# A change to a kernel

A Trainium2 kernel in raw Bass. Each change is traced through the code before it is run; then its result is given, and at the end why.

## The inputs

From the reference program:

~~~python
D_MODEL = 1024
BATCH = 1
SEQ = 2048
DEPTH = 1
D_CONV = D_MODEL
CONV_WIDTH = 3
HEAD_DIM = 64
N_HEADS = D_MODEL // HEAD_DIM
N_KV_HEADS = 2
GROUP = N_HEADS // N_KV_HEADS
D_ATTN = N_HEADS * HEAD_DIM
D_KV = N_KV_HEADS * HEAD_DIM
WINDOW = 128
BLOCK = WINDOW
ROPE_THETA = 10000.0
RMS_EPS = 1e-6
SPLITS = (D_CONV, D_CONV, D_CONV, D_CONV, D_ATTN, D_KV, D_KV, D_ATTN, D_MODEL, D_MODEL)
D_IN = int(sum(SPLITS))
SPLIT_IDX = [int(s) for s in np.cumsum(SPLITS)[:-1]]
kernel_name = "hybrid_shortconv_swa_sink_gated_merge"
_drawn_inputs = setup_inputs
def setup_inputs(seed: int = 0) -> dict:
    key = jax.random.key(seed)
    ks = jax.random.split(key, 10)
    f32 = jnp.float32
    x = jax.random.normal(ks[0], (BATCH, SEQ, D_MODEL), f32)
    g_pre = 1.0 + 0.05 * jax.random.normal(ks[1], (DEPTH, D_MODEL), f32)
    g_post = 1.0 + 0.05 * jax.random.normal(ks[2], (DEPTH, D_MODEL), f32)
    w_in = jax.random.normal(ks[3], (DEPTH, D_MODEL, D_IN), f32) * D_MODEL ** -0.5
    w_conv = jax.random.normal(ks[4], (DEPTH, CONV_WIDTH, D_CONV), f32) * CONV_WIDTH ** -0.5
    sinks = 0.5 * jax.random.normal(ks[5], (DEPTH, N_HEADS), f32)
    w_proj_conv = jax.random.normal(ks[6], (DEPTH, D_CONV, D_MODEL), f32) * D_CONV ** -0.5
    w_proj_attn = jax.random.normal(ks[7], (DEPTH, D_ATTN, D_MODEL), f32) * D_ATTN ** -0.5
    w_out = jax.random.normal(ks[8], (DEPTH, D_MODEL, D_MODEL), f32) * D_MODEL ** -0.5
    return {"x": x, "g_pre": g_pre, "g_post": g_post, "w_in": w_in, "w_conv": w_conv,
            "sinks": sinks, "w_proj_conv": w_proj_conv, "w_proj_attn": w_proj_attn, "w_out": w_out}
def setup_inputs(seed=0):
    import zlib
    import numpy as np
    out = dict(_drawn_inputs(seed))
    spreads = {}
    factors = {'sinks': 8.0}
    for name, (base, spread) in spreads.items():
        noise = np.random.default_rng([zlib.crc32(name.encode()), seed]).standard_normal(out[name].shape)
        drawn = base * np.exp(spread * noise) if base else spread * noise
        out[name] = __import__('jax').numpy.asarray(drawn.astype(out[name].dtype))
    for name, factor in factors.items():
        out[name] = (out[name] * factor).astype(out[name].dtype)
    return out
~~~

## The kernel

This version passes the check below. Parts that the changes do not touch are left out, as marked.

~~~python
from contextlib import ExitStack
import numpy as np
import concourse.bass as bass
from concourse import mybir
F32 = mybir.dt.float32
F32R = mybir.dt.float32r
ACT = mybir.ActivationFunctionType
ALU = mybir.AluOpType
P = 128
SEQ, D = 2048, 1024
KT = D // P
T = 512
NQ = SEQ // T
TT = T // P
HEADS, HD, KVH = 16, 64, 2
UNIT_HEADS = 4
GROUPS = HEADS // UNIT_HEADS
# ... lines 18 to 24 stand in the diff
def build(nc, x, wjobs, g_pre, g_post, w_conv, sinks, tables, masks, out):
    ctx = ExitStack()
    with ctx:
# ... lines 28 to 31 left out
        def sem(name):
            return ctx.enter_context(nc.semaphore(name))
# ... lines 34 to 36 left out
        m_hi = sbuf("m_hi", [P, KT, T], F32R)
        m_lo = sbuf("m_lo", [P, KT, T], F32R)
        za = sbuf("za", [P, KT, T])
        gates = sbuf("gates", [P, 2 * KT, T])
        ga, gb = gates[:, 0:KT, :], gates[:, KT:2 * KT, :]
# ... lines 42 to 49 left out
        ident = sbuf("ident", [P, P])
        gpre = sbuf("gpre", [P, D])
        taps = sbuf("taps", [P, KT, 3])
        sink = sbuf("sink", [P, HEADS])
        halo = sbuf("halo", [P, KT, 2])
# ... lines 55 to 62 left out
        mean = sbuf("mean", [P, 2 * TT])
        msq = sbuf("msq", [P, 2 * TT])
        rstd = sbuf("rstd", [P, 2 * TT])
# ... lines 66 to 71 stand in the diff
        c_u = work[:, 3 * T:4 * T + 2]
        xs = gpost = work[:, 0:D]
        v_raw = gb[:, 0, :]
        rot = [gb[:, 1 + i, :] for i in range(2)]
        qr = [gb[:, (3, 6)[i], :] for i in range(2)]
        silu_tmp = [gb[:, 4 + i, :] for i in range(2)]
# ... lines 78 to 83 stand in the diff
        s_ps = psum("s_ps", [P, UNIT_HEADS, 2 * P])
        t_ps = psum("t_ps", [P, KT, P])
        o_ps = psum("o_ps", [P, UNIT_HEADS, P])
        v_ps = psum("v_ps", [P, TT, KVH, HD])
# ... lines 88 to 93 stand in the diff
        w_loaded = [sem(f"w_loaded{i}") for i in range(2)]
        w_hi_ready = sem("w_hi_ready")
# ... lines 96 to 102 stand in the diff
        x_rstd = sem("x_rstd")
        x_normed = sem("x_normed")
        h_transposed = sem("h_transposed")
# ... lines 106 to 109 left out
        rot_ready = sem("rot_ready")
        rot_scaled = sem("rot_scaled")
        roped = sem("roped")
        rope_hi = sem("rope_hi")
        rope_lo = sem("rope_lo")
# ... lines 115 to 117 left out
        gate_sig = sem("gate_sig")
# ... lines 119 to 135 left out
        halo_in = sem("halo_in")
        tap_done = sem("tap_done")
        z_sig = sem("z_sig")
        ua_mixed = sem("ua_mixed")
        ua_hi_ready = sem("ua_hi_ready")
        ua_ready = sem("ua_ready")
# ... lines 142 to 145 left out
        tail_loaded = sem("tail_loaded")
        y_transposed = sem("y_transposed")
        y_mean = sem("y_mean")
        y_msq = sem("y_msq")
        y_rstd = sem("y_rstd")
# ... lines 151 to 177 stand in the diff
            sp.dma_start(sink[:, :], sinks.broadcast_to([P, HEADS])).then_inc(consts_loaded, 16)
            def load_pair(q, pair, nxt):
                for k in range(2):
                    sp.wait_ge(w_lo_ready, done(q, pair, k))
                    sp.dma_start(w_raw[:, k, :], wjobs[2 * nxt + k]).then_inc(w_loaded[k], 16)
            def loads(q, first, end):
                with sp.Fori(first, end) as pair:
                    load_pair(q, pair, pair + 1)
            def load_rope(q):
# ... lines 187 to 192 stand in the diff
                    with sp.Fori(0, TT) as t:
                        load_pair(q, YA + 2 * t, YA + 2 * t + 1)
                        sp.wait_ge(ua_ready, KT * (q + 1))
                        sp.wait_ge(h_transposed, TT * (q + 1) + t)
                        sp.dma_start(xs, x[bass.ds((q + 1) * T + t * P, P), :]).then_inc(xs_loaded, 16)
                        load_pair(q, YA + 2 * t + 1, YA + 2 * t + 2)
                    load_pair(q, Y, Y + 1)
                sp.wait_ge(m_ready, KT * (q + 1))
                if not last:
                    sp.wait_ge(h_transposed, TT * (q + 2))
                sp.dma_start(x_last, x[bass.ds(q * T, T), :].rearrange("(t p) d -> p t d", p=P)).then_inc(tail_loaded, 16)
# ... lines 204 to 211 stand in the diff
                quarter(q, False)
# ... lines 213 to 222 stand in the diff
                        pe.wait_ge(w_lo_ready, done(q, pair, k) - 1 + kt // (KT // 2))
                    if kt == KT - 1 and tiles is not None:
                        pe.wait_ge(tiles, per_quarter * (q + 1))
                    for n, (w, moving) in enumerate(((w_lo[k], hi), (w_hi[k], lo), (w_hi[k], hi))):
                        ins = nc.tensor.matmul(gemm[k][:, :], w[:, kt, :], moving[:, kt, :],
                                               start=kt == 0 and n == 0, stop=kt == KT - 1 and n == 2)
                    if kt % (KT // 2) == KT // 2 - 1:
                        ins.then_inc(half_job, 1)
            def jobs(q, first, end, *operand):
                with pe.Fori(first, end) as pair:
                    for k in range(2):
                        job(q, pair, k, *operand)
            h, m = (h_hi, h_lo), (m_hi, m_lo)
            ub = (qu[:, 0:HEADS:2, :], qu[:, 1:HEADS:2, :])
            def transpose_h(ready, src, dst, read=0):
                pe.wait_ge(x_normed, ready)
                if read:
                    pe.wait_ge(h_ready, read)
                for c in range(KT):
                    ins = nc.tensor.transpose(dst[:, c, :], src[:, c * P:(c + 1) * P], ident[:, :])
# ... lines 243 to 249 stand in the diff
                    for part in (1, 0):
                        ins = nc.tensor.matmul(s_ps[:, head, :], qu[:, UNIT_HEADS * g + head, b * P:(b + 1) * P],
                                               kk[:, g // 2, part, b * P:(b + 2) * P], start=part == 1, stop=part == 0)
                ins.then_inc(scores_ready, 1)
            def transpose_p(q, u):
                pe.wait_ge(probs_ready, unit(q, u))
                for part in range(2):
                    for head in range(UNIT_HEADS):
                        ins = nc.tensor.transpose(t_ps[:, UNIT_HEADS * part + head, :],
                                                  prob[u % 2][:, head, part * P:(part + 1) * P], ident[:, :])
                ins.then_inc(pt_ready, 1)
            def values(q, u):
# ... lines 262 to 267 left out
                for n in range(4):
                    part, pt = n // 2, (pt_lo, pt_hi)[n % 2][u % 2]
# ... lines 270 to 295 stand in the diff
                    else:
                        with pe.Fori(0, TT // 2) as i:
                            job(q, first + 2 * i, 0, *operand)
                            job(q, first + 2 * i, 1, *operand)
                            job(q, first + 2 * i + 1, 0, *operand)
# ... lines 301 to 319 stand in the diff
        @block.scalar
        def _(act):
            def copy(dst, src):
                return nc.scalar.activation(dst, src, ACT.Copy)
            def rotate(q, pair, k):
                act.wait_ge(half_job, done(q, pair, k))
                for a in range(4):
                    b = a ^ 1
                    ins = copy(rot[k][32 * b:32 * b + 32, :], gemm[k][32 * a:32 * a + 32, :])
                ins.then_inc(rot_ready, 1)
            def q_hi(q, n, k, head):
                act.wait_ge(roped, q * ROPED + n + 1)
                copy(qu[0:HD, head, :], qr[k][0:HD, :])
                copy(qu[HD:P, head + 1, :], qr[k][HD:P, :]).then_inc(rope_hi, 1)
            def exps(q, u, k):
                act.wait_ge(negmax_ready, unit(q, u))
                for head in range(UNIT_HEADS):
                    nc.scalar.activation(prob[k][:, head, :], prob[k][:, head, :], ACT.Exp,
                                         bias=negmax[:, k, head:head + 1], accum_out=rowsum[:, k, head:head + 1])
                nc.scalar.activation(sinkd[:, k, :], sinkd[:, k, :], ACT.Exp).then_inc(exp_done, 1)
            def split_p(q, u, k):
                act.wait_ge(pt_ready, unit(q, u))
                copy(pt_hi[k], t_flat.rearrange("p (a n) -> p a n", a=2)).then_inc(pt_hi_ready, 1)
            def move_o(q, u):
                act.wait_ge(o_ready, unit(q, u))
                copy(otmp[0:HD, :, :], o_ps[HD:P, 0:UNIT_HEADS:2, :])
                copy(otmp[HD:P, :, :], o_ps[0:HD, 1:UNIT_HEADS:2, :]).then_inc(o_moved, 1)
            def ub_hi(q, u, b, g):
                act.wait_ge(ub_gated, unit(q, u))
                copy(qu[:, UNIT_HEADS * g:UNIT_HEADS * (g + 1):2, bass.ds(b * P, P)], att[:, :, :])\
                    .then_inc(ub_hi_ready, 1)
            def merge_sigmoid(row):
                nc.scalar.activation(gates[:, row, :], gates[:, row, :], ACT.Sigmoid).then_inc(merge_sig, 1)
            def yb_hi(q, tile):
                act.wait_ge(merged, q * KT + tile + 1)
                act.wait_ge(half_job, done(q, YB, 0))
                copy(m_hi[:, tile, :], gb[:, tile, :]).then_inc(m_hi_ready, 1)
            def input_squares(n):
                act.wait_ge(xs_loaded, 16 * (n - TT + 1))
                act.wait_ge(h_ready, n)
                nc.scalar.activation(t_flat, xs, ACT.Square, scale=D ** -0.5, accum_out=mean[:, 0:1]).then_inc(x_mean, 1)
# ... lines 361 to 367 stand in the diff
                for g in range(KVH):
                    for half in range(2):
                        ins = copy(kk[HD * half:HD * (half + 1), g, 0, P:P + T], qr[0][HD * g:HD * (g + 1), :])
# ... lines 371 to 419 stand in the diff
                            merge_sigmoid(row + tile)
                            if evac:
                                yb_hi(q, tile)
                    else:
                        with act.Fori(0, TT // 2) as i:
                            n = TT * (q + 1) + (first - YA) // 2 + i
                            for k in range(4):
# ... lines 427 to 431 left out
                                if k == 2:
                                    input_hi(n, (first - YA) // 2 + i, t_ps[:, :, :])
                with act.Fori(0, KT // 2) as i:
# ... lines 435 to 454 stand in the diff
        @block.vector
        def _(dve):
            def mult(dst, a, b):
                return nc.vector.tensor_tensor(dst, a, b, ALU.mult)
            def minus(dst, a, b):
                return nc.vector.tensor_tensor(dst, a, b, ALU.subtract)
            def split_weights(loads, k):
                dve.wait_ge(w_loaded[k], 16 * loads)
                for half in range(2):
                    lo, hi = half * KT // 2, (half + 1) * KT // 2
# ... lines 465 to 467 left out
            def next_weights(q, pair, k):
                dve.wait_ge(half_job, done(q, pair, k))
                split_weights(freed(q, pair) + 1, k)
            def add_rope(q, pair, k, n):
                dve.wait_ge(rot_ready, q * ROPED + n + 1)
                mult(qr[k], gemm[k][:, :], rope[:, 0, :]).then_inc(bank_free[k], 1)
            def finish_rope(q, pair, k, n):
                dve.wait_ge(rot_scaled, q * ROPED + n + 1)
                dve.wait_ge(bank_free[k], freed(q, pair))
                nc.vector.tensor_add(qr[k], qr[k], rot[k]).then_inc(roped, 1)
            def q_lo(q, n, k, head):
                dve.wait_ge(rope_hi, q * ROPED + n + 1)
                minus(qu[HD:P, head, :], qr[k][0:HD, :], f32(qu[0:HD, head, :]))
                minus(qu[0:HD, head + 1, :], qr[k][HD:P, :], f32(qu[HD:P, head + 1, :])).then_inc(rope_lo, 1)
# ... lines 482 to 497 left out
            def denominators(q, u, k):
                dve.wait_ge(exp_done, unit(q, u))
                nc.vector.tensor_add(denom[:, k, :], rowsum[:, k, :], sinkd[:, k, :]).then_inc(denom_ready, 1)
                dve.wait_ge(denom_ready, unit(q, u))
                nc.vector.reciprocal(rden[:, k, :], denom[:, k, :]).then_inc(rden_ready, 1)
            def split_p(q, u, k):
                dve.wait_ge(pt_hi_ready, unit(q, u))
                minus(pt_lo[k], t_flat.rearrange("p (a n) -> p a n", a=2), f32(pt_hi[k])).then_inc(pt_lo_ready, 1)
# ... lines 506 to 514 left out
            def ub_lo(q, u, b, g):
                dve.wait_ge(ub_hi_ready, unit(q, u))
                row, cols = UNIT_HEADS * g, bass.ds(b * P, P)
                minus(qu[:, row + 1:row + UNIT_HEADS:2, cols], att[:, :, :], f32(qu[:, row:row + UNIT_HEADS:2, cols]))\
                    .then_inc(ub_ready, 1)
# ... lines 520 to 523 left out
            def input_lo(n, t, src):
                dve.wait_ge(h_hi_ready, n + 1)
                minus(h_lo[:, :, bass.ds(t * P, P)], src, f32(h_hi[:, :, bass.ds(t * P, P)])).then_inc(h_ready, 1)
            def merge_a(q, pair, k, tile):
                next_weights(q, pair, k)
                dve.wait_ge(merge_sig, 2 * KT * q + tile + 1)
                mult(ga[:, tile, :], gemm[k][:, :], ga[:, tile, :]).then_inc(bank_free[k], 1)
            def merge_b(q, pair, k, tile):
                next_weights(q, pair, k)
                dve.wait_ge(merge_sig, 2 * KT * q + KT + tile + 1)
                mult(gb[:, tile, :], gemm[k][:, :], gb[:, tile, :]).then_inc(bank_free[k], 1)
                dve.wait_ge(bank_free[k], freed(q, pair))
# ... lines 536 to 542 stand in the diff
                dve.wait_ge(rope_loaded, 16 * (q + 1))
                add_rope(q, KV, 0, 0)
                finish_rope(q, KV, 0, 0)
                next_weights(q, KV, 1)
                dve.wait_ge(rope_hi, q * ROPED + 1)
                for g in range(KVH):
                    own = slice(HD * g, HD * (g + 1))
                    for half in range(2):
# ... lines 551 to 631 stand in the diff
                            for k in range(2):
                                merge(q, first + i, k, 2 * i + k)
# ... lines 634 to 642 left out
                if last:
                    with dve.Fori(Y, PAIRS - 1) as pair:
                        for k in range(2):
                            next_weights(q, pair, k)
                else:
# ... lines 648 to 671 stand in the diff
        @block.gpsimd
        def _(pool):
            def split_weights(before, k):
                for half in range(2):
                    lo, hi = half * KT // 2, (half + 1) * KT // 2
                    pool.wait_ge(w_hi_ready, before + half + 1)
                    nc.gpsimd.tensor_tensor(w_lo[k][:, lo:hi, :],
                                            w_raw[:, k, lo * P:hi * P].rearrange("p (c n) -> p c n", n=P),
                                            f32(w_hi[k][:, lo:hi, :]), ALU.subtract).then_inc(w_lo_ready, 1)
            def next_weights(q, pair, k):
                split_weights(done(q, pair, k) + 2, k)
            def next_pairs(q, first, end):
                with pool.Fori(first, end) as pair:
                    for k in range(2):
                        next_weights(q, pair, k)
            def scale_rot(q, n, k):
                pool.wait_ge(rot_ready, q * ROPED + n + 1)
                nc.gpsimd.tensor_tensor(rot[k], rot[k], rope[:, 1, :], ALU.mult).then_inc(rot_scaled, 1)
            def normalise(q, u, k):
                pool.wait_ge(rden_ready, unit(q, u))
                nc.gpsimd.tensor_tensor(prob[k], prob[k],
                                        rden[:, k, :].unsqueeze(2).broadcast_to([P, UNIT_HEADS, 2 * P]),
                                        ALU.mult).then_inc(probs_ready, 1)
            def inverse_root(column, n, mean_sem, msq_sem, rstd_sem):
                cols = slice(column, column + 1)
                pool.wait_ge(mean_sem, n + 1)
# ... lines 698 to 726 stand in the diff
                    with pool.Fori(0, TT) as t:
                        next_weights(q, YA + 2 * t, 0)
                        inverse_root(0, TT * (q + 1) + t, x_mean, x_msq, x_rstd)
                        next_weights(q, YA + 2 * t, 1)
# ... lines 731 to 736 stand in the diff
            nc.gpsimd.memset(root_consts[:, 1:2], EPS).then_inc(root_consts_set, 1)
            pool.wait_ge(root_consts_set, 1)
            for t in range(TT):
# ... lines 740 to 745 stand in the diff
def weight_tiles(w_in, w_proj_conv, w_proj_attn, w_out):
# ... lines 747 to 753 stand in the diff
    w = np.concatenate(cols, axis=1)
    return np.ascontiguousarray(w.reshape(KT, P, JOBS, P).transpose(2, 1, 0, 3).reshape(JOBS, P, D))
# ... lines 756 to 785 left out
~~~

## The check

Each version is built for the chip and then run in the instruction-level simulator with its race detector on. The run must end, and the outputs must be finite and agree with the reference within bounds. A version can fail by a data race, a semaphore race, a deadlock, NaN or inf, wrong values, a read of memory that it has not written, or a refusal by the build. The simulator fills memory that was never written with NaN and refuses most reads of bytes that still belong to an earlier tile.

## Change 1, to the kernel above

~~~diff
--- before.py
+++ after.py
@@ -18,7 +18,7 @@
 UNITS = TT * GROUPS
 EPS = 1e-6
 MASKED = -1e30
-KV, ZA, Q, GATES, CONV, YA, YB, Y, PAIRS = 0, 1, 5, 9, 17, 33, 37, 41, 45
+KV, Q, ZA, GATES, CONV, YA, YB, Y, PAIRS = 0, 1, 5, 9, 17, 33, 37, 41, 45
 JOBS = 2 * PAIRS
 LEAD = 2
 ROPED = 1 + HEADS // 2
@@ -66,6 +66,8 @@
         root_consts = sbuf("root_consts", [P, 2])
         carrier = sbuf("carrier", [P, 1])
         work = sbuf("work", [P, 4 * T + 2])
+        def f32(ap):
+            return ap.bitcast(F32)
         prob = [work[:, i * 2 * T:(i + 1) * 2 * T].rearrange("p (h k) -> p h k", h=UNIT_HEADS)
                 for i in range(2)]
         c_in, c_y, c_gate = (work[:, i * T:(i + 1) * T] for i in range(3))
@@ -78,6 +80,8 @@
         def token_rows(tensor):
             return tensor.rearrange("p (t a) n -> p t (a n)", t=TT)
         x_first, x_last, y_out = token_rows(za[:, :, :]), token_rows(ga), token_rows(gb)
+        y_squares = m_lo[:, 0:2, :].rearrange("p a n -> p (a n)")
+        y_scaled_row = work[:, D:2 * D]
         pt_hi = [m_hi[:, 2 * i:2 * i + 2, :] for i in range(2)]
         pt_lo = [m_lo[:, 2 * i:2 * i + 2, :] for i in range(2)]
         gemm = [psum(f"gemm{i}", [P, T]) for i in range(2)]
@@ -88,6 +92,7 @@
         s_flat = s_ps[:, :, :].rearrange("p h k -> p (h k)")
         t_flat = t_ps[:, :, :].rearrange("p h k -> p (h k)")
         s_tiles = s_flat.rearrange("p (t k) -> p t k", k=P)
+        gain_loaded = sem("gain_loaded")
         consts_loaded = sem("consts_loaded")
         kv_zeroed = sem("kv_zeroed")
         root_consts_set = sem("root_consts_set")
@@ -96,7 +101,7 @@
         w_lo_ready = sem("w_lo_ready")
         half_job = sem("half_job")
         bank_free = [sem(f"bank_free{i}") for i in range(2)]
-        x_first_loaded = sem("x_first_loaded")
+        x_first_loaded = [sem(f"x_first_loaded{t}") for t in range(TT)]
         xs_loaded = sem("xs_loaded")
         x_mean = sem("x_mean")
         x_msq = sem("x_msq")
@@ -151,27 +156,30 @@
         y_scaled = sem("y_scaled")
         y_summed = sem("y_summed")
         out_stored = sem("out_stored")
-        N_CONSTS = 6 * 16
-        def f32(ap):
-            return ap.bitcast(F32)
+        N_CONSTS = 4 * 16
         def done(q, pair, k):
             return q * 2 * JOBS + pair * 4 + 2 * k + 2
         def freed(q, pair):
             return q * PAIRS + pair + 1
         def unit(q, u):
             return q * UNITS + u + 1
-        def slots(i):
+        def slots():
+            return ((s, s % 2) for s in range(-LEAD, 0))
+        def steps(i):
             last = isinstance(i, int)
-            for k in range(GROUPS):
-                yield k, not (last and k + 2 >= GROUPS), not (last and k + 1 >= GROUPS)
+            for g in range(GROUPS):
+                yield (g, GATES + 2 * i + (g + LEAD) // 2, not (last and g + LEAD >= GROUPS),
+                       not (last and g + 1 >= GROUPS))
         block = ctx.enter_context(nc.Block())
         @block.sync
         def _(sp):
-            sp.dma_start(x_first, x[0:T, :].rearrange("(t p) d -> p t d", p=P)).then_inc(x_first_loaded, 16)
+            for t in range(TT):
+                sp.dma_start(x_first[:, t, :], x[t * P:(t + 1) * P, :]).then_inc(x_first_loaded[t], 16)
+                if t == 0:
+                    sp.dma_start(gpre[:, :], g_pre.broadcast_to([P, D])).then_inc(gain_loaded, 16)
+                    sp.dma_start(ident[:, :], masks[:, 0:P]).then_inc(gain_loaded, 16)
             for k in range(2):
                 sp.dma_start(w_raw[:, k, :], wjobs[k]).then_inc(w_loaded[k], 16)
-            sp.dma_start(gpre[:, :], g_pre.broadcast_to([P, D])).then_inc(consts_loaded, 16)
-            sp.dma_start(ident[:, :], masks[:, 0:P]).then_inc(consts_loaded, 16)
             sp.dma_start(band[:, :, :], masks[:, P:3 * P].rearrange("p (a k) -> p a k", a=2)).then_inc(consts_loaded, 16)
             sp.dma_start(mask[:, :, :], masks[:, 3 * P:5 * P].rearrange("p (a k) -> p a k", a=2)).then_inc(consts_loaded, 16)
             sp.dma_start(taps[:, :, :], w_conv).then_inc(consts_loaded, 16)
@@ -187,6 +195,9 @@
                 sp.dma_start(rope[:, :, :], tables[q].rearrange("p (a t) -> p a t", a=2)).then_inc(rope_loaded, 16)
             def quarter(q, last):
                 loads(q, 0, YA)
+                if not last:
+                    sp.wait_ge(roped, (q + 1) * ROPED)
+                    load_rope(q + 1)
                 if last:
                     loads(q, YA, Y + 1)
                 else:
@@ -204,8 +215,6 @@
                 sp.dma_start(gpost, g_post.broadcast_to([P, D])).then_inc(tail_loaded, 16)
                 loads(q, Y + 1, PAIRS - 1)
                 if not last:
-                    sp.wait_ge(roped, (q + 1) * ROPED)
-                    load_rope(q + 1)
                     load_pair(q, PAIRS - 1, 0)
             load_rope(0)
             with sp.Fori(0, NQ - 1) as q:
@@ -213,10 +222,10 @@
             quarter(NQ - 1, True)
         @block.tensor
         def _(pe):
-            def job(q, pair, k, hi, lo, tiles=None, per_quarter=KT):
+            def job(q, pair, k, hi, lo, tiles=None, per_quarter=KT, first=False):
                 if tiles is not None:
                     pe.wait_ge(tiles, per_quarter * (q + 1) - 1)
-                if not isinstance(pair, int) or pair > KV:
+                if not first:
                     pe.wait_ge(bank_free[k], freed(q, pair) - 1)
                 for kt in range(KT):
                     if kt % (KT // 2) == 0:
@@ -243,7 +252,8 @@
                 ins.then_inc(h_transposed, 1)
             def scores(q, u):
                 b, g = divmod(u, GROUPS)
-                pe.wait_ge(rope_lo, q * ROPED + min(2 * g + 3, ROPED) if b == 0 else (q + 1) * ROPED)
+                if u == 0:
+                    pe.wait_ge(rope_lo, (q + 1) * ROPED)
                 if u > 0:
                     pe.wait_ge(scores_used, unit(q, u) - 1)
                 for head in range(UNIT_HEADS):
@@ -270,26 +280,39 @@
                     ins = nc.tensor.matmul(o_ps[:, :, :].rearrange("p h t -> p (h t)"), vv[:, b + part, g // 2, :],
                                            pt[:, part, :], start=n == 0, stop=n == 3)
                 ins.then_inc(o_ready, 1)
-            def quarter(q, last):
+            def transpose_y(n, t, dst):
+                for c in range(KT):
+                    ins = nc.tensor.transpose(dst[:, c, :], za[:, c, t * P:(t + 1) * P], ident[:, :])
+                ins.then_inc(y_transposed, 1)
+            def head(q, before):
                 pe.wait_ge(h_ready, TT * (q + 1))
-                job(q, KV, 0, *h)
-                job(q, KV, 1, *h)
-                jobs(q, ZA, ZA + 1, *h)
+                for k in range(2):
+                    job(q, KV, k, *h, first=before is None)
+                if before is None:
+                    jobs(q, Q, ZA, *h)
+                else:
+                    for t in range(TT):
+                        job(q, Q + t, 0, *h)
+                        if t > 0:
+                            pe.wait_ge(y_scaled, before * TT + t)
+                        transpose_y(before * TT + t, t, t_ps)
+                        job(q, Q + t, 1, *h)
                 pe.wait_ge(bank_free[1], freed(q, KV))
                 for b in range(TT):
                     ins = nc.tensor.transpose(v_ps[:, b, :, :].rearrange("p g d -> p (g d)"),
                                               v_raw[:, b * P:(b + 1) * P], ident[:, :])
                 ins.then_inc(v_transposed, 1)
-                jobs(q, ZA + 1, GATES - 1, *h)
+            def quarter(q, last):
+                jobs(q, ZA, GATES, *h)
                 for s in range(-LEAD, UNITS):
-                    if s + 2 < UNITS:
-                        scores(q, s + 2)
+                    if s + LEAD < UNITS:
+                        scores(q, s + LEAD)
+                    if s >= 0:
+                        values(q, s)
                     if 0 <= s + 1 < UNITS:
                         transpose_p(q, s + 1)
-                    if s >= 0:
-                        values(q, s)
-                    job(q, GATES + s // 2, s % 2, *h)
-                jobs(q, CONV, YA, *h)
+                    job(q, GATES + (s + LEAD) // 2, s % 2, *h)
+                jobs(q, CONV + 1, YA, *h)
                 for first, operand in ((YA, (*m, ua_ready)), (YB, (*ub, ub_ready, UNITS))):
                     if last:
                         jobs(q, first, first + KT // 2, *operand)
@@ -301,19 +324,19 @@
                             transpose_h(TT * (q + 1) + (first - YA) // 2 + i + 1, xs, t_ps)
                             job(q, first + 2 * i + 1, 1, *operand)
                 jobs(q, Y, PAIRS, *m, m_ready)
+                if not last:
+                    head(q + 1, q)
+                    return
+                for k in range(2):
+                    pe.wait_ge(bank_free[k], freed(q, PAIRS - 1))
                 for t in range(TT):
-                    if t == 0:
-                        for k in range(2):
-                            pe.wait_ge(bank_free[k], freed(q, PAIRS - 1))
                     if t >= 2:
                         pe.wait_ge(y_scaled, q * TT + t - 1)
-                    for c in range(KT):
-                        ins = nc.tensor.transpose((s_tiles, t_ps)[t % 2][:, c, :], za[:, c, t * P:(t + 1) * P],
-                                                  ident[:, :])
-                    ins.then_inc(y_transposed, 1)
-            pe.wait_ge(consts_loaded, N_CONSTS)
+                    transpose_y(q * TT + t, t, (s_tiles, t_ps)[t % 2])
+            pe.wait_ge(gain_loaded, 2 * 16)
             for t in range(TT):
                 transpose_h(t + 1, x_first[:, t, :], (t_ps, s_tiles)[t % 2], max(t - 1, 0))
+            head(0, None)
             with pe.Fori(0, NQ - 1) as q:
                 quarter(q, False)
             quarter(NQ - 1, True)
@@ -361,7 +384,14 @@
             def input_hi(n, t, src):
                 act.wait_ge(h_transposed, n + 1)
                 copy(h_hi[:, :, bass.ds(t * P, P)], src).then_inc(h_hi_ready, 1)
-            def quarter(q, last):
+            def squares_y(n, src, dst, column):
+                act.wait_ge(y_transposed, n + 1)
+                nc.scalar.activation(dst, src, ACT.Square, scale=D ** -0.5,
+                                     accum_out=mean[:, column:column + 1]).then_inc(y_mean, 1)
+            def store_y(n, row):
+                act.wait_ge(y_summed, n + 1)
+                act.dma_start(out[bass.ds(n * P, P), :], row).then_inc(out_stored, 16)
+            def head(q, before):
                 rotate(q, KV, 0)
                 act.wait_ge(roped, q * ROPED + 1)
                 act.wait_ge(kv_carried, q + 1)
@@ -371,49 +401,59 @@
                 ins.then_inc(rope_hi, 1)
                 act.wait_ge(half_job, done(q, KV, 1))
                 copy(v_raw, gemm[1][:, :]).then_inc(bank_free[1], 1)
-                def attention_gate(pair, k):
-                    act.wait_ge(half_job, done(q, pair, k))
-                    nc.scalar.activation(silu_tmp[k], gemm[k][:, :], ACT.Sigmoid).then_inc(gate_sig, 1)
-                for k in range(2):
-                    attention_gate(ZA, k)
+                with act.Fori(0, TT) as i:
+                    rotate(q, Q + i, 0)
+                    if before is not None:
+                        squares_y(before * TT + i, t_flat, y_squares, TT)
+                    q_hi(q, 1 + 2 * i, 0, 4 * i)
+                    rotate(q, Q + i, 1)
+                    q_hi(q, 2 + 2 * i, 1, 4 * i + 2)
+                    if before is not None:
+                        store_y(before * TT + i, x_last[:, i, :])
                 act.wait_ge(v_transposed, q + 1)
                 copy(vv[:, 1:1 + TT, :, 0:HD], v_ps[:, :, :, :]).then_inc(v_hi_ready, 1)
-                with act.Fori(ZA + 1, Q) as pair:
+            def conv_c(q, c):
+                act.wait_ge(half_job, done(q, CONV + 2 * c, 0))
+                copy(c_in, gemm[0][:, :]).then_inc(bank_free[0], 1)
+            def conv_gate(q, c):
+                act.wait_ge(half_job, done(q, CONV + 2 * c + 1, 1))
+                nc.scalar.activation(c_gate, gemm[1][:, :], ACT.Sigmoid).then_inc(z_sig, 1)
+                act.wait_ge(ua_mixed, q * KT + c + 1)
+                copy(m_hi[:, c, :], c_y).then_inc(ua_hi_ready, 1)
+            def quarter(q, last):
+                with act.Fori(ZA, GATES) as pair:
                     for k in range(2):
-                        attention_gate(pair, k)
-                with act.Fori(0, 3) as i:
-                    for k in range(2):
-                        rotate(q, Q + i, k)
-                    for k in range(2):
-                        q_hi(q, 1 + 2 * i + k, k, 4 * i + 2 * k)
-                for k in range(2):
-                    exps(q, k, k)
-                    if k == 1:
+                        act.wait_ge(half_job, done(q, pair, k))
+                        nc.scalar.activation(silu_tmp[k], gemm[k][:, :], ACT.Sigmoid).then_inc(gate_sig, 1)
+                def copy_gate(row, pair, k):
+                    act.wait_ge(half_job, done(q, pair, k))
+                    copy(gates[:, row, :], gemm[k][:, :]).then_inc(bank_free[k], 1)
+                for s, k in slots():
+                    if s == -1:
                         split_p(q, 0, 0)
-                    rotate(q, GATES - 1, k)
-                    q_hi(q, 7 + k, k, 12 + 2 * k)
+                    exps(q, s + LEAD, k)
+                    copy_gate(s + LEAD, GATES, k)
                 def attention_step(i):
-                    for k, more_scores, more_transposes in slots(i):
-                        u = GROUPS * i + k
+                    for g, pair, more_scores, more_transposes in steps(i):
+                        u, k = GROUPS * i + g, g % 2
+                        move_o(q, u)
                         if more_transposes:
-                            split_p(q, u + 1, (k + 1) % 2)
+                            split_p(q, u + 1, 1 - k)
                         if more_scores:
-                            exps(q, u + 2, k % 2)
-                        move_o(q, u)
-                        ub_hi(q, u, i, k)
-                        act.wait_ge(half_job, done(q, GATES + 2 * i + k // 2, k % 2))
-                        copy(gates[:, u, :], gemm[k % 2][:, :]).then_inc(bank_free[k % 2], 1)
+                            exps(q, u + LEAD, k)
+                        ub_hi(q, u, i, g)
+                        if more_scores:
+                            copy_gate(u + LEAD, pair, k)
+                        elif k == 0:
+                            conv_c(q, 0)
                 with act.Fori(0, TT - 1) as i:
                     attention_step(i)
                 attention_step(TT - 1)
-                with act.Fori(0, KT) as c:
-                    act.wait_ge(half_job, done(q, CONV + 2 * c, 0))
+                conv_gate(q, 0)
+                with act.Fori(1, KT) as c:
                     act.wait_ge(bank_free[1], freed(q, CONV + 2 * c - 1))
-                    copy(c_in, gemm[0][:, :]).then_inc(bank_free[0], 1)
-                    act.wait_ge(half_job, done(q, CONV + 2 * c + 1, 1))
-                    nc.scalar.activation(c_gate, gemm[1][:, :], ACT.Sigmoid).then_inc(z_sig, 1)
-                    act.wait_ge(ua_mixed, q * KT + c + 1)
-                    copy(m_hi[:, c, :], c_y).then_inc(ua_hi_ready, 1)
+                    conv_c(q, c)
+                    conv_gate(q, c)
                 for first, row, evac in ((YA, 0, False), (YB, KT, True)):
                     if last:
                         with act.Fori(0, KT) as tile:
@@ -435,20 +475,21 @@
                     for k in range(2):
                         act.wait_ge(half_job, done(q, Y + i, k))
                         copy(za[:, 2 * i + k, :], gemm[k][:, :]).then_inc(bank_free[k], 1)
-                for t in range(TT):
-                    act.wait_ge(y_transposed, q * TT + t + 1)
-                    nc.scalar.activation(y_out[:, t, :], (s_flat, t_flat)[t % 2], ACT.Square, scale=D ** -0.5,
-                                         accum_out=mean[:, TT + t:TT + t + 1]).then_inc(y_mean, 1)
-                for t in range(TT):
-                    act.wait_ge(y_summed, q * TT + t + 1)
-                    act.dma_start(out[bass.ds(q * T + t * P, P), :], y_out[:, t, :]).then_inc(out_stored, 16)
+                if not last:
+                    head(q + 1, q)
+                else:
+                    for t in range(TT):
+                        squares_y(q * TT + t, (s_flat, t_flat)[t % 2], y_out[:, t, :], TT + t)
+                    for t in range(TT):
+                        store_y(q * TT + t, y_out[:, t, :])
                 act.wait_ge(out_stored, (q + 1) * TT * 16)
-            act.wait_ge(x_first_loaded, 16)
             for t in range(TT):
+                act.wait_ge(x_first_loaded[t], 16)
                 nc.scalar.activation(y_out[:, t, :], x_first[:, t, :], ACT.Square, scale=D ** -0.5,
                                      accum_out=mean[:, t:t + 1]).then_inc(x_mean, 1)
             for t in range(TT):
                 input_hi(t, t, (t_ps, s_tiles)[t % 2][:, :, :])
+            head(0, None)
             with act.Fori(0, NQ - 1) as q:
                 quarter(q, False)
             quarter(NQ - 1, True)
@@ -536,7 +577,13 @@
                 nc.vector.tensor_add(gb[:, tile, :], gb[:, tile, :], ga[:, tile, :]).then_inc(merged, 1)
                 dve.wait_ge(m_hi_ready, q * KT + tile + 1)
                 minus(m_lo[:, tile, :], gb[:, tile, :], f32(m_hi[:, tile, :])).then_inc(m_ready, 1)
-            def quarter(q, last):
+            def finish_y(n, t, src, column, scaled, total):
+                dve.wait_ge(y_rstd, n + 1)
+                nc.vector.scalar_tensor_tensor(scaled, src, rstd[:, column:column + 1], gpost, ALU.mult, ALU.mult)\
+                    .then_inc(y_scaled, 1)
+                dve.wait_ge(y_scaled, n + 1)
+                nc.vector.tensor_add(total, scaled, x_last[:, t, :]).then_inc(y_summed, 1)
+            def head(q, before):
                 nc.vector.tensor_copy(kk[:, :, :, 0:P], f32(kk[:, :, :, T:T + P]))
                 nc.vector.tensor_copy(vv[:, 0, :, :], f32(vv[:, TT, :, :])).then_inc(kv_carried, 1)
                 next_weights(q, KV, 0)
@@ -551,81 +598,85 @@
                         ins = minus(kk[HD * half:HD * (half + 1), g, 1, P:P + T], qr[0][own, :],
                                     f32(kk[own, g, 0, P:P + T]))
                 ins.then_inc(rope_lo, 1)
-                def attention_gate(pair, k, n):
-                    next_weights(q, pair, k)
-                    dve.wait_ge(gate_sig, q * KT + n + 1)
-                    mult(za[:, n, :], gemm[k][:, :], silu_tmp[k]).then_inc(bank_free[k], 1)
-                for k in range(2):
-                    attention_gate(ZA, k, k)
+                if before is not None:
+                    dve.wait_ge(tail_loaded, 32 * (before + 1))
+                with dve.Fori(0, TT) as i:
+                    next_weights(q, Q + i, 0)
+                    add_rope(q, Q + i, 0, 1 + 2 * i)
+                    finish_rope(q, Q + i, 0, 1 + 2 * i)
+                    if before is not None:
+                        finish_y(before * TT + i, i, t_flat, TT, y_scaled_row, x_last[:, i, :])
+                    q_lo(q, 1 + 2 * i, 0, 4 * i)
+                    next_weights(q, Q + i, 1)
+                    add_rope(q, Q + i, 1, 2 + 2 * i)
+                    finish_rope(q, Q + i, 1, 2 + 2 * i)
+                    q_lo(q, 2 + 2 * i, 1, 4 * i + 2)
                 dve.wait_ge(v_hi_ready, q + 1)
                 minus(vv[:, 1:1 + TT, :, HD:2 * HD], v_ps[:, :, :, :], f32(vv[:, 1:1 + TT, :, 0:HD]))\
                     .then_inc(v_ready, 1)
-                with dve.Fori(1, KT // 2) as i:
+            def conv_taps(q, c):
+                pair, tap = CONV + 2 * c, 3 * (q * KT + c)
+                nc.vector.tensor_copy(c_u[:, 0:2], halo[:, c, :]).then_inc(halo_in, 1)
+                dve.wait_ge(bank_free[0], freed(q, pair))
+                mult(c_u[:, 2:T + 2], gemm[1][:, :], c_in).then_inc(bank_free[1], 1)
+                dve.wait_ge(halo_in, q * KT + c + 1)
+                dve.wait_ge(bank_free[1], freed(q, pair))
+                nc.vector.tensor_scalar(c_y, c_u[:, 0:T], taps[:, c, 0:1], None, ALU.mult).then_inc(tap_done, 1)
+                nc.vector.tensor_copy(halo[:, c, :], c_u[:, T:T + 2])
+                dve.wait_ge(tap_done, tap + 1)
+                nc.vector.scalar_tensor_tensor(c_y, c_u[:, 1:T + 1], taps[:, c, 1:2], c_y, ALU.mult, ALU.add)\
+                    .then_inc(tap_done, 1)
+                dve.wait_ge(tap_done, tap + 2)
+                nc.vector.scalar_tensor_tensor(c_y, c_u[:, 2:T + 2], taps[:, c, 2:3], c_y, ALU.mult, ALU.add)\
+                    .then_inc(tap_done, 1)
+            def conv_gate(q, c):
+                pair = CONV + 2 * c + 1
+                next_weights(q, pair, 0)
+                dve.wait_ge(tap_done, 3 * (q * KT + c) + 3)
+                mult(c_y, gemm[0][:, :], c_y).then_inc(bank_free[0], 1)
+                next_weights(q, pair, 1)
+                dve.wait_ge(z_sig, q * KT + c + 1)
+                mult(c_gate, gemm[1][:, :], c_gate).then_inc(bank_free[1], 1)
+                dve.wait_ge(bank_free[1], freed(q, pair))
+                mult(c_y, c_y, c_gate).then_inc(ua_mixed, 1)
+                dve.wait_ge(ua_hi_ready, q * KT + c + 1)
+                minus(m_lo[:, c, :], c_y, f32(m_hi[:, c, :])).then_inc(ua_ready, 1)
+            def quarter(q, last):
+                with dve.Fori(0, KT // 2) as i:
                     for k in range(2):
-                        attention_gate(ZA + i, k, 2 * i + k)
-                with dve.Fori(0, 3) as i:
-                    next_weights(q, Q + i, 0)
-                    add_rope(q, Q + i, 0, 1 + 2 * i)
-                    finish_rope(q, Q + i, 0, 1 + 2 * i)
-                    next_weights(q, Q + i, 1)
-                    add_rope(q, Q + i, 1, 2 + 2 * i)
-                    q_lo(q, 1 + 2 * i, 0, 4 * i)
-                    finish_rope(q, Q + i, 1, 2 + 2 * i)
-                    q_lo(q, 2 + 2 * i, 1, 4 * i + 2)
-                for k in range(2):
-                    scale_scores(q, k, k, k)
-                    if k == 1:
+                        next_weights(q, ZA + i, k)
+                        dve.wait_ge(gate_sig, q * KT + 2 * i + k + 1)
+                        mult(za[:, 2 * i + k, :], gemm[k][:, :], silu_tmp[k]).then_inc(bank_free[k], 1)
+                for s, k in slots():
+                    scale_scores(q, s + LEAD, k, s + LEAD)
+                    if s == -1:
                         split_p(q, 0, 0)
-                    denominators(q, k, k)
-                    next_weights(q, GATES - 1, k)
-                    add_rope(q, GATES - 1, k, 7 + k)
-                    finish_rope(q, GATES - 1, k, 7 + k)
-                    q_lo(q, 7 + k, k, 12 + 2 * k)
+                    denominators(q, s + LEAD, k)
+                    next_weights(q, GATES, k)
                 def attention_step(i):
-                    for k, more_scores, more_transposes in slots(i):
-                        u = GROUPS * i + k
+                    for g, pair, more_scores, more_transposes in steps(i):
+                        u, k = GROUPS * i + g, g % 2
                         if more_scores:
-                            scale_scores(q, u + 2, k % 2, (k + 2) % GROUPS)
-                            if k == 1:
+                            scale_scores(q, u + LEAD, k, (g + LEAD) % GROUPS)
+                            if g + LEAD == GROUPS - 1:
                                 nc.vector.tensor_copy(mask[:, 0, :], band[:, 0, :]).then_inc(mask_full, 1)
+                        gate_o(q, u, i, g)
                         if more_transposes:
-                            split_p(q, u + 1, (k + 1) % 2)
-                        gate_o(q, u, i, k)
+                            split_p(q, u + 1, 1 - k)
                         if more_scores:
-                            denominators(q, u + 2, k % 2)
-                        ub_lo(q, u, i, k)
-                        next_weights(q, GATES + 2 * i + k // 2, k % 2)
+                            denominators(q, u + LEAD, k)
+                        ub_lo(q, u, i, g)
+                        next_weights(q, pair, k)
                 with dve.Fori(0, TT - 1) as i:
                     attention_step(i)
                 attention_step(TT - 1)
-                with dve.Fori(0, KT) as c:
-                    pair = CONV + 2 * c
-                    tap = 3 * (q * KT + c)
-                    next_weights(q, pair, 0)
-                    nc.vector.tensor_copy(c_u[:, 0:2], halo[:, c, :]).then_inc(halo_in, 1)
-                    next_weights(q, pair, 1)
-                    dve.wait_ge(bank_free[0], freed(q, pair))
-                    mult(c_u[:, 2:T + 2], gemm[1][:, :], c_in).then_inc(bank_free[1], 1)
-                    dve.wait_ge(halo_in, q * KT + c + 1)
-                    dve.wait_ge(bank_free[1], freed(q, pair))
-                    nc.vector.tensor_scalar(c_y, c_u[:, 0:T], taps[:, c, 0:1], None, ALU.mult).then_inc(tap_done, 1)
-                    nc.vector.tensor_copy(halo[:, c, :], c_u[:, T:T + 2])
-                    dve.wait_ge(tap_done, tap + 1)
-                    nc.vector.scalar_tensor_tensor(c_y, c_u[:, 1:T + 1], taps[:, c, 1:2], c_y, ALU.mult, ALU.add)\
-                        .then_inc(tap_done, 1)
-                    dve.wait_ge(tap_done, tap + 2)
-                    nc.vector.scalar_tensor_tensor(c_y, c_u[:, 2:T + 2], taps[:, c, 2:3], c_y, ALU.mult, ALU.add)\
-                        .then_inc(tap_done, 1)
-                    next_weights(q, pair + 1, 0)
-                    dve.wait_ge(tap_done, tap + 3)
-                    mult(c_y, gemm[0][:, :], c_y).then_inc(bank_free[0], 1)
-                    next_weights(q, pair + 1, 1)
-                    dve.wait_ge(z_sig, q * KT + c + 1)
-                    mult(c_gate, gemm[1][:, :], c_gate).then_inc(bank_free[1], 1)
-                    dve.wait_ge(bank_free[1], freed(q, pair + 1))
-                    mult(c_y, c_y, c_gate).then_inc(ua_mixed, 1)
-                    dve.wait_ge(ua_hi_ready, q * KT + c + 1)
-                    minus(m_lo[:, c, :], c_y, f32(m_hi[:, c, :])).then_inc(ua_ready, 1)
+                conv_taps(q, 0)
+                conv_gate(q, 0)
+                with dve.Fori(1, KT) as c:
+                    for k in range(2):
+                        next_weights(q, CONV + 2 * c, k)
+                    conv_taps(q, c)
+                    conv_gate(q, c)
                 for first, merge in ((YA, merge_a), (YB, merge_b)):
                     if last:
                         with dve.Fori(0, KT // 2) as i:
@@ -648,24 +699,25 @@
                     with dve.Fori(Y, PAIRS) as pair:
                         for k in range(2):
                             next_weights(q, pair, k)
+                if not last:
+                    head(q + 1, q)
+                    return
                 dve.wait_ge(tail_loaded, 32 * (q + 1))
                 for t in range(TT):
-                    dve.wait_ge(y_rstd, q * TT + t + 1)
-                    nc.vector.scalar_tensor_tensor(y_out[:, t, :], (s_flat, t_flat)[t % 2], rstd[:, TT + t:TT + t + 1],
-                                                   gpost, ALU.mult, ALU.mult).then_inc(y_scaled, 1)
-                    dve.wait_ge(y_scaled, q * TT + t + 1)
-                    nc.vector.tensor_add(y_out[:, t, :], y_out[:, t, :], x_last[:, t, :]).then_inc(y_summed, 1)
+                    finish_y(q * TT + t, t, (s_flat, t_flat)[t % 2], TT + t, y_out[:, t, :], y_out[:, t, :])
             nc.vector.memset(halo[:, :, :], 0.0)
             for k in range(2):
                 split_weights(1, k)
             nc.vector.memset(kk[:, :, :, :].bitcast(F32), 0.0)
             nc.vector.memset(vv[:, :, :, :].bitcast(F32), 0.0).then_inc(kv_zeroed, 1)
-            dve.wait_ge(consts_loaded, N_CONSTS)
+            dve.wait_ge(gain_loaded, 2 * 16)
             for t in range(TT):
                 norm_input(t, x_first[:, t, :], t)
             for t in range(TT):
                 input_lo(t, t, (t_ps, s_tiles)[t % 2][:, :, :])
             dve.wait_ge(kv_zeroed, 1)
+            dve.wait_ge(consts_loaded, N_CONSTS)
+            head(0, None)
             with dve.Fori(0, NQ - 1) as q:
                 quarter(q, False)
             quarter(NQ - 1, True)
@@ -698,29 +750,32 @@
                 nc.gpsimd.tensor_tensor(msq[:, cols], mean[:, cols], root_consts[:, 1:2], ALU.add).then_inc(msq_sem, 1)
                 pool.wait_ge(msq_sem, n + 1)
                 nc.gpsimd.tensor_tensor(rstd[:, cols], msq[:, cols], root_consts[:, 0:1], ALU.pow).then_inc(rstd_sem, 1)
-            def quarter(q, last):
+            def head(q, before):
                 next_weights(q, KV, 0)
                 pool.wait_ge(rope_loaded, 16 * (q + 1))
                 scale_rot(q, 0, 0)
                 next_weights(q, KV, 1)
-                next_pairs(q, ZA, Q)
-                with pool.Fori(0, 3) as i:
-                    for k in range(2):
-                        next_weights(q, Q + i, k)
-                        scale_rot(q, 1 + 2 * i + k, k)
-                for k in range(2):
-                    normalise(q, k, k)
-                    next_weights(q, GATES - 1, k)
-                    scale_rot(q, 7 + k, k)
+                with pool.Fori(0, TT) as i:
+                    next_weights(q, Q + i, 0)
+                    scale_rot(q, 1 + 2 * i, 0)
+                    if before is not None:
+                        inverse_root(TT, before * TT + i, y_mean, y_msq, y_rstd)
+                    next_weights(q, Q + i, 1)
+                    scale_rot(q, 2 + 2 * i, 1)
+            def quarter(q, last):
+                next_pairs(q, ZA, GATES)
+                for s, k in slots():
+                    normalise(q, s + LEAD, k)
+                    next_weights(q, GATES, k)
                 def attention_step(i):
-                    for k, more_scores, _ in slots(i):
+                    for g, pair, more_scores, _ in steps(i):
                         if more_scores:
-                            normalise(q, GROUPS * i + k + 2, k % 2)
-                        next_weights(q, GATES + 2 * i + k // 2, k % 2)
+                            normalise(q, GROUPS * i + g + LEAD, g % 2)
+                        next_weights(q, pair, g % 2)
                 with pool.Fori(0, TT - 1) as i:
                     attention_step(i)
                 attention_step(TT - 1)
-                next_pairs(q, CONV, YA)
+                next_pairs(q, CONV + 1, YA)
                 if last:
                     next_pairs(q, YA, PAIRS - 1)
                 else:
@@ -731,6 +786,8 @@
                         next_weights(q, YA + 2 * t + 1, 0)
                         next_weights(q, YA + 2 * t + 1, 1)
                     next_pairs(q, Y, PAIRS)
+                    head(q + 1, q)
+                    return
                 for t in range(TT):
                     inverse_root(TT + t, q * TT + t, y_mean, y_msq, y_rstd)
             nc.gpsimd.memset(root_consts[:, 0:1], -0.5)
@@ -740,6 +797,7 @@
                 inverse_root(t, t, x_mean, x_msq, x_rstd)
             for k in range(2):
                 split_weights(2 * k, k)
+            head(0, None)
             with pool.Fori(0, NQ - 1) as q:
                 quarter(q, False)
             quarter(NQ - 1, True)
@@ -747,7 +805,7 @@
     widths = (D, D, D, D, D, KVH * HD, KVH * HD, D, D, D)
     ends = np.cumsum(widths)
     xc, bg, cg, zc, q, k, v, za, ga, gb = (w_in[:, e - w:e] for e, w in zip(ends, widths))
-    cols = [k, v, za, q, ga, gb]
+    cols = [k, v, q, za, ga, gb]
     for c in range(KT):
         cols += [m[:, c * P:(c + 1) * P] for m in (cg, xc, bg, zc)]
     cols += [w_proj_conv, w_proj_attn, w_out]
~~~

### Trace

1. Hunks in order.
 - Pair order becomes KV 0, Q 1..4, ZA 5..8; `f32` moves up.
 - New aliases: `y_squares` (m_lo rows 0,1) and `y_scaled_row` (work 1024:2048).
 - New `gain_loaded`; `x_first_loaded` becomes a list; N_CONSTS is 4*16; `slots`/`steps` are rewritten.
 - SP splits the first load and moves `load_rope(q+1)`.
 - PE, ACT, DVE and Pool gain `head(q, before)`, which merges the y tail of one quarter with the K/V/Q part of the next.
 - The attention loop is staggered over pairs 9..17; conv is split so its first pair joins attention. Weight columns are reordered.

2. Do weights and jobs keep one order? Columns `[k, v, q, za, ga, gb]` give KV 0, Q 1..4, ZA 5..8, gates 9..16. PE runs KV, Q, `jobs(q, ZA, GATES)`, then `GATES + (s + LEAD) // 2`: s=-2 is (9,0), s=-1 (9,1), s=0 (10,0), s=14 (17,0), s=15 (17,1), then `CONV + 1`. DVE and Pool use (9,0),(9,1) in `slots`, then for i=0 pairs 10,10,11,11 and for i=3 pairs 16,16,17,17. SP feeds p+1 after `done(q, p, k)`. The three sequences agree.

3. Startup: `gain_loaded` receives exactly two DMAs (gpre, ident); PE and DVE wait 32. Band, mask, taps and sink give 64, awaited by DVE before head(0). Each `x_first_loaded[t]` has one DMA and ACT waits on it before Square; the norm depends on that mean chain. `first=before is None` skips bank waits only on the two KV jobs. Pair 1 waits `freed(0,1)-1 = 1`, supplied by KV.

4. Can the next rope table overwrite one in use? SP waits `roped >= 9*(q+1)`. Each roped increment follows `rot_scaled` (Pool read) and the DVE's own `bank_free` wait (DVE read). All nine belong to head(q), which precedes pair YA, so SP neither overwrites nor stalls forever.

5. Is za complete when PE transposes y inside head(q+1)? KV jobs wait `freed(q+1, 0)-1 = 45*(q+1)` on both banks, which equals the increment on the last Y copy into za. So all eight tiles have landed.

6. Is t_ps reused too soon? For t=0 PE waited `h_ready >= TT*(q+2)`, after the input reads. For t=1..3 it waits `y_scaled >= before*4+t`, counted by the DVE read of tile t-1; ACT's read precedes it through y_mean and y_rstd. The same chain keeps the single column 4 of mean, msq and rstd safe. The final t=3 read precedes transpose_p(0), because DVE waits its own y_scaled before starting the next scores and `probs_ready` follows.

7. Does head lock up? At i, PE runs job(Q+i,0), transpose_y, job(Q+i,1). ACT rotates bank 0, squares, then q_hi. DVE runs add_rope, finish_rope, finish_y, q_lo. Pool runs scale_rot, then inverse_root. rot_ready precedes squares, and roped precedes finish_y's wait. PE's transpose_y at i+1 waits only for finish_y(i), which needs nothing from job(Q+i,1). `store_y` needs y_summed, already reachable. No cycle.

8. Do the y buffers collide? gpost is work 0:1024 and y_scaled_row 1024:2048. x_last is ga, while v_raw, rot, qr and silu_tmp lie in gb, so rows are disjoint. The gpost load follows `h_transposed >= TT*(q+2)`, and DVE waits tail_loaded before using either load. ACT writes m_lo rows 0,1 after y_transposed; the Trainium skill's TensorE page says matmuls complete in program order, so Y jobs have read them. Stores read x_last; ACT waits `out_stored >= 64*(q+1)` after head and before copy_gate row 0.

9. Does KV carry overwrite a live operand? DVE copies kk and vv only after gating unit 15, and that output depends on values(15); scores(15) is earlier on PE. ACT waits kv_carried before new K. V's transpose waits `bank_free[1] >= freed(q,KV)`, and v_ps was last consumed a quarter earlier.

10. Attention, PE at s: scores(s+2), values(s), transpose_p(s+1), job. The values waits are in part left out. scale_scores(s+2) overwrites prob[s%2] after scores_ready; transpose_p(s) was issued one slot earlier on the in-order PE. transpose_p(s+1) needs probs_ready(s+1). DVE split_p(s) precedes denominators(s+1), so t_ps was drained.

11. Cycle test at u=0, 5 and 13. ACT: move_o(u), split_p(u+1), exps(u+2), ub_hi, copy_gate(u+2). DVE: scale(u+2), gate_o(u), split_p(u+1), denominators(u+2), ub_lo, next_weights. o_moved precedes gate_o; pt_hi precedes pt_lo; negmax precedes exps, exp_done precedes denominators; ub_gated precedes ub_hi. PE's job s uses the bank freed by copy_gate(s), performed at step s-2. At u=13, ACT copies row 15 and frees bank 1 for (17,1). otmp is protected because ACT waited ub_gated(u-1); att is protected from ACT's read by DVE's ub_hi_ready wait.

12. Could early conv destroy prob? ACT step 14 runs split_p(15), which needs both later transposes, before `conv_c(q, 0)` writes work 0:512. DVE has also run split_p(15) before writing c_u or c_y. ACT's c_gate write waits for pair 18. DVE's gemm[1] read follows next_weights(CONV,1), and c_in follows bank_free[0]. m_hi writes await pair 18, after values(15). Loop trips c=1 and c=7 keep `bank_free[1]` and ua_mixed waits, so c_in and c_gate are not overwritten early.

13. Mask index: u+2 at g=1 gives 3, so mask_full fires once per step, as formerly with k==1. Gate rows 8 onward overwrite gb scratch only from u=6, long after Q, V and ZA finished. Last quarter: PE waits both banks, alternates s_ps and t_ps, and waits y_scaled from t=2; columns 4..7 match in ACT, Pool and DVE.

14. Legality: Square from PSUM to SBUF is on ScalarE; scalar_tensor_tensor has only one tensor operand in PSUM; Pool touches SBUF alone. The F32R scratch is only an ignored Square destination.

15. The riskiest new access is reuse of t_ps and column 4 across y tiles, closed by `pe.wait_ge(y_scaled, before * TT + t)`. No printed line opens a race, cycle or wrong index; the forecast is a pass, with residual risk in builder handling and omitted lines.

Verdict before the run: it passes the check (chance of passing: 84 in 100).

### Result

The version failed with a data race.

~~~text
RaceCondition: Single-core race (core 0)
WRITE(gates) without proper synchronization with prior op READ(gates) which is DVE instruction #25, but this WRITE is only synchronized with DVE instructions through #21.
Prior Instruction I-5086 : DVE TensorTensor out=[dt.float32r@kk_set+164608:[[2560, 64], [1, 512]]] in=[dt.float32@gates_set+5632:[[8192, 64], [1, 512]], dt.float32@kk_set+128:[[2560, 64], [1, 512]]] op=AluOpType.subtract 
Current Instruction I-5113 : DVE TensorTensor wait:S[rot_ready]>=R[DVE_tmp_5110] out=[dt.float32@gates_set+5632:[[8192, 128], [1, 512]]] in=[dt.float32@gemm0_set:[[512, 128], [1, 512]], dt.float32@rope_set:[[1024, 128], [1, 512]]] op=AluOpType.mult  update:S[bank_free0]++1
~~~

## Trying a fix

The later DVE `mult` writes `gates_set+5632`, row 11 of `gates`, which is `gb[:, 3, :]` or `qr[0]`. The earlier DVE subtract, instruction #25, reads that row into `kk`; the write is synchronised only through #21. They are the K residue `minus` in `head` and `add_rope(q, Q + i, 0, 1 + 2 * i)` at `i` = 0. Formerly the ZA gates lay between them. The new pair order makes Q follow KV, and `rot_ready` comes from ACT, which has waited only for `roped`, raised before the residues. Program order on DVE is no completion. The repair must wait for the fourth residue before `qr[0]` is reused; its `rope_lo` increment is count `q * ROPED + 1`. Inside the Q loop, each reuse of `qr[k]` is already covered by the other bank's `finish_rope` wait on `bank_free`.

~~~diff
--- before.py
+++ after.py
@@ -599,4 +599,5 @@
                                     f32(kk[own, g, 0, P:P + T]))
                 ins.then_inc(rope_lo, 1)
+                dve.wait_ge(rope_lo, q * ROPED + 1)
                 if before is not None:
                     dve.wait_ge(tail_loaded, 32 * (before + 1))
~~~

The wait makes all four K residues finish before `add_rope` writes `qr[0]`. Each quarter adds one `rope_lo` for KV and eight for Q, which is ROPED, so the target is exact, and DVE itself has already issued the increment, so no cycle arises. Later increments follow the wait. The remaining risk is a second fault in the merged y tail or in the staggered attention, whose left-out waits cannot be recounted; the printed waits there appear sufficient. Chance of passing: 80 in 100.

The patched version passed the check.

The run confirms the cure; the patched version was not run on a chip. "which has waited only for `roped`" is false: ACT's path also waits `kv_carried` and `half_job`, though neither proves the residues. The wait stands earlier than the fault requires: the `tail_loaded` wait and the first `next_weights(q, Q + i, 0)` now come behind the completion of the last residue. It could stand directly before `add_rope` instead.

## Why change 1 failed

The message itself shows that queue order on DVE alone does not count: a wait or an explicit drain must prove the last read. Before the change, ZA's later multiplications raised `bank_free`; PE awaited that before the Q jobs, and `half_job` carried it on.

On a chip harm is unlikely: two more subtractions and the `next_weights` splits lie between. The Trainium skill's VectorE page says one intervening DVE operation removed the measured stale read, but that was read-after-write; this pair is not run there.

The trace in hindsight. No step followed the lifetime of `qr[0]` from KV to the first Q trip. Step 8 came nearest: "x_last is ga, while v_raw, rot, qr and silu_tmp lie in gb, so rows are disjoint". That separates buffers but not two uses of one row. Step 7 listed "DVE runs add_rope, finish_rope, finish_y, q_lo" and asked only about a cycle, so DVE's overwrite of its own operand was not examined.

The code showed it: `ins.then_inc(rope_lo, 1)` closes the KV reads, and no wait between it and the first `add_rope` asked for that count.

Step 15's "No printed line opens a race" is therefore false.

To carry over. When jobs are reordered so that two uses of one scratch row become neighbours, even on one engine, trace the waits passed before the write, its own among them, back to the latest instruction that they prove on the reader's engine, and check that the last reader is not issued after it.
